# A change to a kernel

A Trainium2 kernel in raw Bass for eight cores. Each change is traced through the code before it is run; then its result is given, and at the end why.

## The inputs

From the reference program:

~~~python
D_MODEL = 1024
BATCH = 1
SEQ = 512
DEPTH = 2
N_Q_HEADS = 16
N_KV_HEADS = 2
HEAD_DIM = 64
Q_PER_KV = N_Q_HEADS // N_KV_HEADS
WINDOW = 128
ATTN_BLOCK = 128
ROPE_THETA = 500000.0
ROT_DIM = HEAD_DIM // 4
SGU_WIDTH = 1024
SGU_GROUPS = 8
SGU_GROUP_DIM = SGU_WIDTH // SGU_GROUPS
SGU_CHUNK = 128
FFN_DIM = 2816
CONV_WIDTH = 3
NORM_EPS = 1e-6
Q_END = N_Q_HEADS * HEAD_DIM
K_END = Q_END + N_KV_HEADS * HEAD_DIM
V_END = K_END + N_KV_HEADS * HEAD_DIM
Z_END = V_END + 2 * SGU_WIDTH
IN_COLS = Z_END + 2 * D_MODEL
kernel_name = "hybrid_gmlp_swa_sink_convffn_adaln"
_drawn_inputs = setup_inputs
def setup_inputs(seed: int = 0) -> dict:
    key = jax.random.key(seed)
    ks = jax.random.split(key, 24)
    L, D = DEPTH, D_MODEL
    nrm = lambda k, shape, s: jax.random.normal(k, shape, jnp.float32) * s
    offsets = jax.random.randint(ks[2], (BATCH, 1), 0, 2048, dtype=jnp.int32)
    return {
        "x": nrm(ks[0], (BATCH, SEQ, D), 1.0),
        "c": nrm(ks[1], (BATCH, D), 1.0),
        "positions": offsets + jnp.arange(SEQ, dtype=jnp.int32)[None, :],
        "ada_w": nrm(ks[3], (L, D, 6 * D), D ** -0.5),
        "ada_b": nrm(ks[4], (L, 6 * D), 0.02),
        "norm1_w": 1.0 + nrm(ks[5], (L, D), 0.05),
        "w_in": nrm(ks[6], (L, D, IN_COLS), D ** -0.5),
        "attn_sinks": nrm(ks[7], (L, N_Q_HEADS), 0.5),
        "sgu_ln_w": 1.0 + nrm(ks[8], (L, SGU_WIDTH), 0.05),
        "sgu_ln_b": nrm(ks[9], (L, SGU_WIDTH), 0.02),
        "sgu_w": nrm(ks[10], (L, SGU_GROUPS, SGU_CHUNK, SGU_CHUNK), SGU_CHUNK ** -0.5),
        "sgu_b": 1.0 + nrm(ks[11], (L, SGU_GROUPS, SGU_CHUNK), 0.05),
        "proj_a": nrm(ks[12], (L, SGU_WIDTH, D), SGU_WIDTH ** -0.5),
        "proj_b": nrm(ks[13], (L, N_Q_HEADS * HEAD_DIM, D), (N_Q_HEADS * HEAD_DIM) ** -0.5),
        "w_out": nrm(ks[14], (L, D, D), D ** -0.5),
        "norm2_w": 1.0 + nrm(ks[15], (L, D), 0.05),
        "ffn_w_gate": nrm(ks[16], (L, D, FFN_DIM), D ** -0.5),
        "ffn_w_up": nrm(ks[17], (L, D, FFN_DIM), D ** -0.5),
        "ffn_conv_w": nrm(ks[18], (L, CONV_WIDTH, FFN_DIM), CONV_WIDTH ** -0.5),
        "ffn_conv_b": nrm(ks[19], (L, FFN_DIM), 0.01),
        "ffn_w_down": nrm(ks[20], (L, FFN_DIM, D), FFN_DIM ** -0.5),
        "final_norm_w": 1.0 + nrm(ks[21], (D,), 0.05),
    }
def setup_inputs(seed=0):
    import zlib
    import numpy as np
    out = dict(_drawn_inputs(seed))
    spreads = {}
    factors = {'attn_sinks': 8.0, 'sgu_ln_w': 3.954, 'sgu_ln_b': 8.0, 'sgu_b': 2.833, 'ffn_conv_b': 8.0}
    for name, (base, spread) in spreads.items():
        noise = np.random.default_rng([zlib.crc32(name.encode()), seed]).standard_normal(out[name].shape)
        drawn = base * np.exp(spread * noise) if base else spread * noise
        out[name] = __import__('jax').numpy.asarray(drawn.astype(out[name].dtype))
    for name, factor in factors.items():
        out[name] = (out[name] * factor).astype(out[name].dtype)
    return out
~~~

## The kernel

This version passes the check below. Parts that the changes do not touch are left out, as marked.

~~~python
import math
from contextlib import ExitStack
import numpy as np
import concourse.bass as bass
from concourse import mybir
from concourse.alu_op_type import AluOpType as ALU
F32 = mybir.dt.float32
F32R = mybir.dt.float32r
I32 = mybir.dt.int32
ACT = mybir.ActivationFunctionType
P = 128
D = 1024
S = 512
DEPTH = 2
HEADS = 16
KV_HEADS = 2
HD = 64
ROT = HD // 4
WINDOW = 128
THETA = 500000.0
SGU = 1024
GROUPS = 8
CHUNK = 128
FFN = 2816
CONV = 3
EPS = 1e-6
DT = D // P
FT = FFN // P
Q_END = HEADS * HD
K_END = Q_END + KV_HEADS * HD
V_END = K_END + KV_HEADS * HD
U_END = V_END + SGU
Z_END = U_END + SGU
BC = 2 * P
CORES = 8
OWN = S // CORES
HALO = CONV - 1
COLS_X = OWN + DEPTH * (HALO + WINDOW)
# ... lines 39 to 41 left out
NI = [COLS_X - i for i in IN0]
NM = [COLS_X - m for m in MAIN0]
NO = [COLS_X - o for o in OUT0]
def rows_of(n):
    return [min(P, n - b) for b in range(0, n, P)]
KEY_ROWS = [rows_of(n) for n in NI]
Q_ROWS = [rows_of(n) for n in NM]
NM0, KB0 = NM[0], len(KEY_ROWS[0])
MIXES = sum(2 * len(q) for q in Q_ROWS)
MASKS = sum(len(q) for q in Q_ROWS)
C_IDENT = 0
C_VALID = C_IDENT + P
C_MASK = C_VALID + COLS_X
C_MIX = C_MASK + MASKS * 2 * P
C_END = C_MIX + MIXES * P
V_FREQ, V_SIGN, V_ROT, V_ADAB = range(4)
V_N1, V_N2, V_CW = (V_ADAB + n * DT for n in (6, 7, 8))
V_CB = V_CW + CONV * FT
V_LAYER = V_CB + FT - V_ADAB
V_FN = V_ADAB + DEPTH * V_LAYER
V_END_COLS = V_FN + DT
MAGIC = 1.5 * 2.0 ** 23
TWO_PI = 2.0 * math.pi
# ... lines 65 to 67 left out
PI_IN = float(np.nextafter(np.float32(math.pi), np.float32(0)))
NEG = -1.0e30
SEGS = [(k, min(k + DT, FT)) for k in range(0, FT, DT)]
ADA_GROUPS = 6 * DEPTH
ADA_FIRST = 2
ADA_TILES = (ADA_GROUPS - ADA_FIRST) * DT
SH1, SC1, G1, SH2, SC2, G2 = range(6)
RING, SPLIT, ADA_RING = 5, 4, 6
HI_AHEAD, LO_AHEAD = 3, 2
IDLE_SUM, IDLE_NORM = 6, 14
UNITS = [DT * len(q) for q in Q_ROWS]
HALVED = (("ZV", "G", "UP", "D"), ())
ADA_DOTS = {"U": (0, 1, 1, 1), "ZV": (2,) * 4, "GA": (3, 4, 3, 4), "GB": (4, 3, 4, 3), "PA": (2, 3, 2, 3),
            "PB": (2,) * 4, "G": (0, 0) + (0, 1) * 4 + (0,), "UP": (0,) + (1,) * 10, "D": (3, 3, 3, 0)}
class User:
    def __init__(self, kind, l, i, blocks):
        self.kind, self.l, self.i, self.blocks = kind, l, i, blocks
        self.steps = []
def schedule():
    users, blocks, tiles = [], [], []
    waiting = list(range(ADA_FIRST, ADA_GROUPS))
    def add(kind, l, i, parts=0, kts=(DT,)):
        mine = []
        for n in range(parts):
            mine.append(len(blocks))
            blocks.append((l, kind, i * parts + n if parts > 1 else i, kts[n % len(kts)]))
            dots = ADA_DOTS.get(kind, (0,) * 11)[i] if l == 0 else 0
            if kind == "D":
                dots = dots * (n + 1) // parts - dots * n // parts
            for _ in range(dots):
                tiles.append(len(blocks) - 1 + LO_AHEAD)
        users.append(User(kind, l, i, mine))
        if parts:
            add_sums(l)
    def add_sums(l):
        while waiting and len(tiles) >= DT * (waiting[0] - ADA_FIRST + 1) \
                and len(blocks) > tiles[DT * (waiting[0] - ADA_FIRST + 1) - 1]:
            users.append(User("ADA", l, waiting.pop(0), []))
    def add_norm(l, i):
        add("RMS", l, i)
        if i:
            add_sums(l)
        add("NORM", l, i)
    for l in range(DEPTH):
        add_norm(l, 2 * l)
        add("KV", l, 0, 1)
        for kind in ("U", "ZV", "Q"):
            for i in range(4):
                add(kind, l, i, 1)
        for i in range(4):
            add("MIX", l, i)
            add("GA", l, i, 1)
        for kind in ("GB", "PA", "PB", "O"):
            for i in range(4):
                add(kind, l, i, 1)
# ... lines 123 to 140 left out
        after = next(p for p, u in enumerate(users) if u.l == l and u.kind == "PB")
        spans.append(range(mine[0] - 1, max(mine[-1] + 1, after)))
    for p, u in enumerate(users):
        slots = range(2) if any(p in span for span in spans) else range(4)
        u.p, u.slot = p, None
        if u.kind not in ("NORM", "ADA"):
            u.slot = min(slots, key=lambda n: last_use[n])
            u.nth, u.prev = used[u.slot], last_use[u.slot]
            u.upper = used[2:]
            used[u.slot] += 1
            last_use[u.slot] = p
        u.t = counts.setdefault(("T", u.l), 0)
        u.aux = counts.setdefault("aux", 0)
        if u.kind in ("RMS", "MIX"):
            counts["aux"] += 1
        elif joined(u) or turned(u):
            counts[("T", u.l)] += 1
    return users, blocks, tiles
def halved(l, kind):
    return kind in HALVED[l]
def joined(u):
    return halved(u.l, u.kind) and u.kind in ("G", "UP")
def turned(u):
    return u.l == DEPTH - 1 and u.kind in ("UP", "D")
def upright(u):
    return u.kind == "ZV" and not halved(u.l, "ZV")
def put_off(u):
    return joined(u) and u.kind == "UP" and u.i < FT // 2 - 1
def parts_ahead(u, ahead):
    return [b + ahead for b in u.blocks] if u is not None else []
class Chain:
    def __init__(self, eng, sem):
        self.eng, self.sem, self.n = eng, sem, 0
    def count(self, ins):
        ins.then_inc(self.sem, 1)
        self.n += 1
    def link(self, ins):
        self.count(ins)
        self.eng.wait_ge(self.sem, self.n)
def trunk_kernel(nc, x, positions, consts, cols, cond, weights, ada0, ada, sinks, ln, mixw, mixb, out):
# ... lines 181 to 184 left out
    first_b = {(l, kind, i): b for b, (l, kind, i, _) in reversed(list(enumerate(blocks)))}
    pieces = [b for b, (l, kind, _, _) in enumerate(blocks) if halved(l, kind)]
    offsets = np.cumsum([0] + [P * kt * BC for _, _, _, kt in blocks]).tolist()
    def place(name, shape, dtype, offset):
        return nc.alloc_sbuf_tensor_at(name, shape, dtype, offset=offset)
    o = [192]
    def at(name, shape, dtype):
        t = place(name, shape, dtype, o[0])
        o[0] += -(-4 * int(np.prod(shape[1:])) // 32) * 32
        return t
    X = at("X", [P, DT, COLS_X], F32)
    shared = o[0]
    block_bytes = 4 * DT * BC
    h_at = o[0]
    o[0] += 4 * DT * 2 * NI[0]
    H = [place(f"H{l}", [P, DT, 2, NI[l]], F32R, h_at) for l in range(DEPTH)]
    mixers = o[0]
    HF, YS, YA, GA, GB, LN, MIXB, FF, VT, M = ([] for _ in range(10))
    for l in range(DEPTH):
        o[0] = mixers
        HF.append(at(f"HF{l}", [P, DT, NI[l]], F32))
        after_h = o[0]
        YS.append(at(f"YS{l}", [P, DT, NM[l]], F32))
        one = 4 * DT * NM[l]
        YA.append(place(f"YA{l}", [P, DT, NM[l]], F32, h_at))
        GA.append(place(f"GA{l}", [P, DT, NM[l]], F32, h_at + 2 * one))
        if l == 0:
            MIXB.append(place(f"MIXB{l}", [P, GROUPS, NM[l]], F32, h_at + one))
            LN.append(place(f"LN{l}", [P, 2, SGU], F32, h_at + 2 * one))
            assert 2 * one + 4 * 2 * SGU <= 4 * DT * 2 * NI[l]
        if halved(l, "D"):
            FF.append(place(f"FF{l}", [P, FT, 2, NO[l]], F32R, mixers))
        else:
            FF.append(place(f"FF{l}", [P, FT, NO[l]], F32, after_h))
        values = o[0]
        M.append(at(f"M{l}", [P, DT, NM[l]], F32))
        GB.append(at(f"GB{l}", [P, DT, NM[l]], F32))
        VT.append(place(f"VT{l}", [P, len(KEY_ROWS[l]), SGU], F32, values))
        o[0] = max(o[0], values + 4 * len(KEY_ROWS[l]) * SGU,
                   mixers + 4 * FT * 2 * NO[l] if halved(l, "D") else after_h + 4 * FT * NO[l])
        if l == 0:
            mixers_end = o[0]
    mixers_free, o[0] = o[0], mixers_end
    ln_at = o[0]
    LN.append(at("LN1", [P, 2, SGU], F32))
    MIXB.append(at("MIXB1", [P, GROUPS, NM[1]], F32))
    MIXW = at("MIXW", [P, GROUPS, CHUNK], F32)
    MWM = at("MWM", [P, 4, 2, CHUNK], F32)
    in_h = 4 * DT * 2 * NI[0] // (4 * D)
    ADA0 = [place(f"ADA0{j}", [P, D], F32, h_at + 4 * D * j if j < in_h else mixers + 4 * DT * NI[0] + 4 * D * (j - in_h))
            for j in range(ADA_FIRST * DT)]
    assert mixers + 4 * DT * NI[0] + 4 * D * (ADA_FIRST * DT - in_h) <= o[0] + 4 * DT * NM0
    CV = place("CV", [P, 2, 2, NO[0]], F32, o[0])
    QF = at("QF", [P, DT, NM0], F32)
    assert len(tiles) == ADA_TILES
    ada_at = o[0]
    ADA = at("ADA", [P, ADA_RING, D], F32)
    wh_at = o[0]
    WH = at("WH", [P, SPLIT, DT, BC], F32R)
    w_at, slot_from, ada_slots = [], [], []
    for n in range(RING):
        w_at.append(o[0])
        slot_from.append(None)
        o[0] += block_bytes
    last_down = first_b[(1, "KV", 0)] - 1
    for offset, end, after in ((h_at + 4 * DT * 2 * NI[1], h_at + 4 * DT * 2 * NI[0], first_b[(0, "UP", FT // 2 - 1)]),
                               (mixers_free, ln_at, last_down),
                               (wh_at, wh_at + SPLIT * block_bytes, pieces[-1]),
                               (ada_at, ada_at + 4 * ADA_RING * D, tiles[-1] - LO_AHEAD)):
        offset = -(-offset // 32) * 32
        while offset + block_bytes <= end:
            if offset >= ada_at and offset < ada_at + 4 * ADA_RING * D:
                ada_slots.append(len(w_at))
# ... lines 258 to 260 left out
    WS = [place(f"WS{n}", [P, DT, BC], F32, offset) for n, offset in enumerate(w_at)]
    WL = [place(f"WL{n}", [P, DT, BC], F32R, offset) for n, offset in enumerate(w_at)]
    w_slot, w_after, w_count = [], [], []
    for b in range(len(blocks)):
        slot = min((n for n, a in enumerate(slot_from) if a is None or a < b), key=lambda n: -1 if slot_from[n] is None else slot_from[n])
# ... lines 266 to 272 left out
        while w_after[b + 1] is None or w_after[b + 1] <= used - LO_AHEAD - 2:
            b += 1
        tile_load.append(b)
    COND = at("COND", [P, D], F32)
    ADA_SUM = at("ADA_SUM", [P, ADA_GROUPS * DT], F32)
    KP = at("KP", [P, KV_HEADS, NI[0]], F32)
    VF = at("VF", [P, KB0, P], F32)
    over = o[0]
    SM = at("SM", [P, 2, 2, 2 * P + 1], F32)
    PT = at("PT", [P, 2, 2, P], F32)
    VRAW = place("VRAW", [P, COLS_X], F32, over)
    FIN = place("FIN", [P, DT, OWN], F32, over)
    CROW = place("CROW", [P, D], F32, over)
    NAT = at("NAT", [P, P], F32)
    LOSB = at("LOSB", [P, 2, NM0], F32)
    POS, POSF = place("POS", [P, COLS_X], I32, o[0] - 4 * 2 * NM0), place("POSF", [P, COLS_X], F32, o[0])
    ACC = place("ACC", [P, COLS_X], F32, o[0])
    TMP = at("TMP", [P, 2, NM0], F32)
    T3 = place("T3", [P, COLS_X], F32, o[0])
    SQ = at("SQ", [P, 2, COLS_X], F32)
    RMS = at("RMS", [P, COLS_X], F32)
    COS = at("COS", [P, COLS_X], F32)
    SIN = at("SIN", [P, COLS_X], F32)
    CST = at("CST", [P, C_END], F32)
    COL = at("COL", [P, V_END_COLS], F32)
    ONES = at("ONES", [P, P], F32)
    MOD = at("MOD", [P, DEPTH, 6 * DT], F32)
    SINK = at("SINK", [P, DEPTH, DT, KV_HEADS], F32)
    WSC = at("WSC", [P, DT], F32)
    EPSC = at("EPSC", [P, 1], F32)
    ROOT = at("ROOT", [P, 1], F32)
    MX = at("MX", [P, 2, 2], F32)
    NMX = at("NMX", [P, 2, 2], F32)
    DEN = at("DEN", [P, 2, 2], F32)
    RDEN = at("RDEN", [P, 2, 2], F32)
    BN = at("BN", [P, KB0, 24], F32)
    MV = at("MV", [P, KB0, 2], F32)
    SD = at("SD", [P, KB0], F32)
    RSV = at("RSV", [P, KB0], F32)
    assert o[0] <= nc.sbuf_usable_end, (o[0], nc.sbuf_usable_end)
    IDENT = CST[:, C_IDENT:C_IDENT + P]
    def column(l, c):
        return COL[:, l * V_LAYER + c:l * V_LAYER + c + 1]
    def mod_cols(l, group):
        return MOD[:, l, group * DT:(group + 1) * DT]
    def attn_mask(l, qb):
        c = C_MASK + (l * len(Q_ROWS[0]) + qb) * 2 * P
        return CST[:, c:c + 2 * P]
    def mix_mask(l, qb, kb):
        c = C_MIX + (l * 2 * len(Q_ROWS[0]) + 2 * qb + kb) * P
        return CST[:, c:c + P]
    def unit(l, w):
        t, qb = divmod(w, len(Q_ROWS[l]))
        return t, qb, Q_ROWS[l][qb], KEY_ROWS[l][qb:qb + 2]
    UNIT0 = [sum(UNITS[:l]) for l in range(DEPTH)]
    with ExitStack() as ctx:
        def sem(name):
            return ctx.enter_context(nc.semaphore(name))
        PS = ctx.enter_context(nc.psum_tensor("PS", [P, 8, 512], F32))
        S_BANK, T_BANK, O_BANK = 4, 6, 7
        w_loaded = [sem(f"w_loaded{n}") for n in range(len(WS))]
        w_hi, w_lo, w_done = sem("w_hi"), sem("w_lo"), sem("w_done")
        bank_free = [sem(f"bank_free{n}") for n in range(4)]
        aux_done = sem("aux_done")
# ... lines 337 to 339 left out
        cond_in, cond_ready, ada0_sum, mod_ready = sem("cond_in"), sem("cond_ready"), sem("ada0_sum"), sem("mod_ready")
        ada_loaded = [sem(f"ada_loaded{n}") for n in range(ADA_RING)]
        ada_sum = sem("ada_sum")
        sq_ready, sq_added = sem("sq_ready"), sem("sq_added")
        xn_ready, wsc_ready = sem("xn_ready"), sem("wsc_ready")
        nt_scaled, h_pre, h_hi, h_plain, h_ready = sem("nt_scaled"), sem("h_pre"), sem("h_hi"), sem("h_plain"), sem("h_ready")
        k_rope, v_raw, v_trans = sem("k_rope"), sem("v_raw"), sem("v_trans")
        ln_var, ln_root, vn_ready = (sem(n) for n in ("ln_var", "ln_root", "vn_ready"))
        ln_in, mix_in, mw_ready = sem("ln_in"), sem("mix_in"), sem("mw_ready")
        y_ready = sem("y_ready")
        q_ready, s_ready, nm_ready, p_ready = sem("q_ready"), sem("s_ready"), sem("nm_ready"), sem("p_ready")
        pn_ready, pt_ready, pt_copied = sem("pn_ready"), sem("pt_ready"), sem("pt_copied")
        o_ready, ya_ready = sem("o_ready"), sem("ya_ready")
        m_ready = sem("m_ready")
        cv_pre, cv_silu, f_hi, f_ready = sem("cv_pre"), sem("cv_silu"), sem("f_hi"), sem("f_ready")
        cols_in, rest_in, const_in, masks_in, pos_in, x_in, sinks_in = (
            sem(n) for n in ("cols_in", "rest_in", "const_in", "masks_in", "pos_in", "x_in", "sinks_in"))
# ... lines 357 to 360 left out
        block = ctx.enter_context(nc.Block())
        def free(u):
            return bank_free[u.slot]
        def wait_freed(eng, u):
            eng.wait_ge(bank_free[u.slot], u.nth + 1)
        def wait_mod(eng, n):
            eng.wait_ge(mod_ready, groups.index(n) + 1)
        def user(kind, l, i):
            return by_name[kind, l, i]
        def result(u):
            if turned(u):
                return PS[:, 2 * u.slot + 1, 0:P].rearrange("p (a n) -> p a n", a=2)
            return PS[:, 2 * u.slot:2 * u.slot + 2, 0:NM[u.l]]
        def wait_result(eng, u):
            if joined(u):
                eng.wait_ge(t_sum, u.t + 1)
            elif turned(u):
                eng.wait_ge(t_turned, u.t + 1)
            else:
                eng.wait_ge(w_done, u.blocks[-1] + 1)
        def wait_loaded(eng, b):
            eng.wait_ge(w_loaded[w_slot[b]], 16 * w_count[b])
        def wait_lo(eng, b):
            eng.wait_ge(w_lo, pieces.index(b) + 1)
        def piece(b):
            return pieces.index(b) % SPLIT
        def wait_f(eng, l, i):
            if halved(l, "D"):
                eng.wait_ge(f_ready, FT // 2 * l + i + 1)
            else:
                wait_freed(eng, user("UP", l, i))
        def norm_start(nn):
            return OUT0[-1] if nn == 2 * DEPTH else IN0[nn // 2] if nn % 2 == 0 else MAIN0[nn // 2]
        def norm_aux(nn):
            return aux_of[("RMS", min(nn // 2, DEPTH - 1), nn)]
        @block.sync
        def _(sp):
            def load_weights(b):
                sp.dma_start(WS[w_slot[b]][:, 0:blocks[b][3]], weights[offsets[b]:offsets[b + 1]]
                             .rearrange("(p k n) -> p k n", p=P, k=blocks[b][3])).then_inc(w_loaded[w_slot[b]], 16)
            sp.dma_start(CROW[0:1, :], cond).then_inc(cond_in, 16)
            for k in range(DT):
                for j in (SC1 * DT + k, SH1 * DT + k):
                    sp.dma_start(ADA0[j][:], ada0[j]).then_inc(ada0_in[j], 16)
                if k == 1:
                    sp.dma_start(X[:], x).then_inc(x_in, 16)
                if k == DT // 2:
                    load_weights(0)
                    sp.dma_start(CST[:, 0:C_VALID], consts[:, 0:C_VALID]).then_inc(const_in, 16)
            for b, (l, kind, i, kt) in enumerate(blocks):
                if b == 0:
                    continue
                if (l, kind, i) == (0, "GA", 0):
                    sp.wait_ge(w_done, first_b[0, "ZV", 3] + 1)
                    sp.dma_start(LN[0][:], ln[0:1].to_broadcast([P, 2, SGU])).then_inc(ln_in, 16)
                    sp.dma_start(MIXB[0][:], mixb[0:1, :, 0:NM[0]].to_broadcast([P, GROUPS, NM[0]])).then_inc(mix_in, 16)
                    sp.dma_start(MIXW[:], mixw[0]).then_inc(mix_in, 16)
                if (l, kind, i, b) == (0, "D", 0, first_b[0, "D", 0]):
                    sp.wait_ge(w_done, first_b[0, "O", 3] + 1)
                    sp.wait_ge(mw_ready, 4)
                    sp.dma_start(LN[1][:], ln[1:2].to_broadcast([P, 2, SGU])).then_inc(ln_in, 16)
                    sp.dma_start(MIXB[1][:], mixb[1:2, :, 0:NM[1]].to_broadcast([P, GROUPS, NM[1]])).then_inc(mix_in, 16)
                    sp.dma_start(MIXW[:], mixw[1]).then_inc(mix_in, 16)
                for t in range(ADA_TILES):
                    if tile_load[t] == b:
                        if t >= ADA_RING:
                            sp.wait_ge(ada_sum, t - ADA_RING + 1)
                        sp.dma_start(ADA[:, t % ADA_RING], ada[t]).then_inc(ada_loaded[t % ADA_RING], 16)
                if w_after[b] is not None:
                    sp.wait_ge(w_done, w_after[b] + 1)
                if w_slot[b] in ada_slots and w_count[b] == 1:
                    sp.wait_ge(ada_sum, ADA_TILES)
                load_weights(b)
                if b == first_b[0, "U", 3]:
                    sp.dma_start(COL[:, V_N2:], cols[:, V_N2:]).then_inc(rest_in, 16)
                    sp.dma_start(CST[:, C_VALID:], consts[:, C_VALID:]).then_inc(masks_in, 16)
                    sp.dma_start(SINK[:].rearrange("p l t h -> p (l t h)"), sinks.to_broadcast([P, DEPTH * HEADS])).then_inc(sinks_in, 16)
            sp.wait_ge(fin_ready, DT)
            sp.dma_start(out, FIN[:]).then_inc(out_stored, 16)
            sp.wait_ge(out_stored, 16)
        @block.tensor
        def _(pe):
            mm = nc.tensor.matmul
            def take(u):
                if u.nth:
                    pe.wait_ge(bank_free[u.slot], u.nth)
            def second(u):
                if u is None:
                    return
                if u.kind == "KV":
                    pe.wait_ge(const_in, 16)
                    pe.wait_ge(v_raw, u.l + 1)
                    for kb, rows in enumerate(KEY_ROWS[u.l]):
                        ins = nc.tensor.transpose(PS[0:rows, 2 * u.slot + 1, kb * P:(kb + 1) * P],
                                                  VRAW[:, kb * P:kb * P + rows], IDENT)
                    ins.then_inc(v_trans, 1)
                elif upright(u):
                    pe.wait_ge(z_curved, u.i + 1)
                    for a in range(2):
                        for kb, rows in enumerate(KEY_ROWS[u.l]):
                            ins = nc.tensor.transpose(PS[0:rows, 2 * u.slot + a, BC + kb * P:BC + (kb + 1) * P],
                                                      CV[:, u.i % 2, a, kb * P:kb * P + rows], IDENT)
                    ins.then_inc(z_turned, 1)
                elif turned(u):
                    pe.wait_ge(n_copied, u.t + 1)
                    nc.tensor.transpose(PS[:, 2 * u.slot + 1, 0:P], NAT[:], IDENT).then_inc(t_turned, 1)
# ... lines 467 to 480 left out
            def transposes(l, w):
                t, qb, q, rows = unit(l, w)
                n = UNIT0[l] + w
                pe.wait_ge(pn_ready, n + 1)
                if n:
                    pe.wait_ge(pt_copied, n)
                for kb in range(2):
                    for h in range(KV_HEADS):
                        c = (2 * kb + h) * P
                        ins = nc.tensor.transpose(PS[0:rows[kb], T_BANK, c:c + q],
                                                  SM[0:q, n % 2, h, kb * P:kb * P + rows[kb]], IDENT[0:q, 0:q])
                ins.then_inc(pt_ready, 1)
# ... lines 493 to 506 left out
            def middle(u, before):
                second(before)
                for w in u.steps:
                    if 0 <= w - 2 < UNITS[u.l]:
                        transposes(u.l, w - 2)
                    if 0 <= w - 3 < UNITS[u.l]:
                        outputs(u.l, w - 3)
# ... lines 514 to 569 left out
            def idle_work(u, count):
                for _ in range(count):
                    mm(PS[:, 2 * u.slot + 1, 0:P], ONES[:], ONES[:], start=True, stop=True)
            def never(k):
                pass
# ... lines 575 to 582 left out
            for u in users:
# ... lines 584 to 593 left out
                if u.kind == "RMS":
# ... lines 595 to 604 left out
                    mm(PS[:, 2 * s, 0:n], ONES[:], SQ[:, 0, 0:n], start=False, stop=False)
                    mm(PS[:, 2 * s, 0:n], ONES[:], SQ[:, 1, 0:n], start=False, stop=True).then_inc(aux_done, 1)
                    if 0 < i < 2 * DEPTH:
                        idle_work(u, IDLE_NORM)
                elif u.kind == "KV":
                    plain(u, HF[l], 0, NI[l], lambda k: pe.wait_ge(h_plain, DT * l + k + 1), before)
                elif upright(u):
                    plain(u, HF[l], 0, NI[l], never, before)
                elif u.kind == "ZV":
# ... lines 614 to 618 left out
                    for kb, rows in enumerate(KEY_ROWS[l]):
# ... lines 620 to 623 left out
                            mm(dst, xh, WH[:, w, k, :], start=k == 0, stop=False)
                            mm(dst, xh, WL[w_slot[b]][:, k, :], start=False, stop=False)
                            ins = mm(dst, xl, WH[:, w, k, :], start=False, stop=k == DT - 1)
                        if kb == len(KEY_ROWS[l]) - 2:
                            middle(u, before)
                    ins.then_inc(w_done, 1)
                elif u.kind == "MIX":
                    pe.wait_ge(vn_ready, sum(len(r) for r in KEY_ROWS[:l + 1]))
                    pe.wait_ge(mw_ready, 4 * l + i + 1)
                    for g in range(2):
                        for qb, q in enumerate(Q_ROWS[l]):
                            for kb in range(2):
                                r = slice(0, KEY_ROWS[l][qb + kb])
                                ins = mm(PS[:, 2 * s + g, qb * P:qb * P + q], VT[l][r, qb + kb, (2 * i + g) * P:(2 * i + g + 1) * P],
                                         MWM[r, 2 * qb + kb, g, 0:q], start=kb == 0, stop=kb == 1)
                    ins.then_inc(aux_done, 1)
                    middle(u, before)
                elif u.kind in ("U", "Q", "GA", "GB"):
                    plain(u, HF[l], MAIN0[l] - IN0[l], NM[l], never, before)
                elif u.kind == "PA":
                    plain(u, YS[l], 0, NM[l], lambda k: pe.wait_ge(y_ready, 4 * l + k // 2 + 1) if i == 0 and k % 2 == 0 else None, before)
                elif u.kind == "PB":
                    if i == 0:
                        pe.wait_ge(ya_ready, UNIT0[l] + UNITS[l])
                    plain(u, YA[l], 0, NM[l], never, before)
                elif u.kind == "O":
                    plain(u, M[l], 0, NM[l], lambda k: pe.wait_ge(m_ready, 4 * l + k // 2 + 1) if i == 0 and k % 2 == 0 else None, before)
                elif turned(u) and u.kind == "UP":
                    by_rows(u, HF[l], OUT0[l] - IN0[l], never, before)
                elif turned(u):
                    by_rows(u, FF[l], 0, lambda k: wait_f(pe, l, k // 2) if i == 0 and k % 2 == 0 else None, before)
                elif u.kind in ("G", "UP"):
                    c0 = MAIN0[l] if u.kind == "G" or halved(l, "UP") else OUT0[l]
# ... lines 657 to 665 left out
        def _(act):
            A = nc.scalar.activation
            def hi(b):
                if b >= len(blocks):
                    return
                kt = blocks[b][3]
                if b not in pieces:
                    return
                wait_loaded(act, b)
                if pieces.index(b) >= SPLIT:
                    act.wait_ge(w_done, pieces[pieces.index(b) - SPLIT] + 1)
                A(WH[:, piece(b), 0:kt], WS[w_slot[b]][:, 0:kt], ACT.Copy).then_inc(w_hi, 1)
            def squares(nn, k):
                c0 = norm_start(nn)
                if k >= 2:
                    act.wait_ge(sq_added, nn * (DT - 2) + k - 1)
                A(SQ[:, k % 2, 0:COLS_X - c0], X[:, k, c0:], ACT.Square).then_inc(sq_ready, 1)
# ... lines 683 to 702 left out
            def consume(u):
# ... lines 704 to 709 left out
                elif u.kind == "NORM":
# ... lines 711 to 714 left out
                    if i % 2 == 0:
                        if i:
                            wait_mod(act, 6 * l + SH1)
                        for k in range(DT):
                            if not i:
                                act.wait_ge(ada0_sum, 2 * k + 2)
                                act.wait_ge(wsc_ready, k + 1)
                            act.wait_ge(xn_ready, DT * l + k + 1)
                            A(HF[l][:, k], HF[l][:, k], ACT.Identity, bias=mod_cols(l, SH1)[:, k:k + 1],
                              scale=WSC[:, k:k + 1]).then_inc(h_plain, 1)
                    else:
                        for k in range(DT):
                            act.wait_ge(h_pre, k + 1)
                            A(H[l][:, k, 0, c0 - IN0[l]:], HF[l][:, k, c0 - IN0[l]:], ACT.Copy).then_inc(h_hi, 1)
                elif u.kind == "KV" and halved(l, "ZV"):
                    for k in range(DT):
                        act.wait_ge(h_plain, DT * l + k + 1)
                        A(H[l][:, k, 0, :], HF[l][:, k], ACT.Copy).then_inc(h_hi, 1)
                elif u.kind == "ZV" and not upright(u):
                    act.wait_ge(w_done, u.blocks[0] + 1)
                    for kb, rows in enumerate(KEY_ROWS[l]):
                        ins = A(VT[l][0:rows, kb, i * BC:(i + 1) * BC],
                                PS[0:rows, 2 * u.slot + kb // 2, (kb % 2) * BC:(kb % 2 + 1) * BC], ACT.Gelu)
                    ins.then_inc(free(u), 1)
                elif u.kind == "U":
                    wait_result(act, u)
                    A(YS[l][:, two], result(u), ACT.Gelu).then_inc(free(u), 1)
                elif u.kind == "Q" and i == 0:
                    act.wait_ge(ln_var, l + 1)
                    A(SD[:], MV[:, :, 1], ACT.Sqrt, bias=EPSC[:, 0:1]).then_inc(ln_root, 1)
                elif u.kind in ("GA", "GB"):
                    wait_result(act, u)
                    if u.kind == "GB" and i == 0:
                        act.wait_ge(y_ready, 4 * (l + 1))
                    A((GA if u.kind == "GA" else GB)[l][:, two, 0:n], result(u), ACT.Tanh, scale=0.5).then_inc(free(u), 1)
                elif u.kind in ("O", "D"):
                    wait_freed(act, u)
# ... lines 752 to 765 left out
            def late(u):
                if u is not None and u.kind in ("G", "UP"):
                    n = NO[u.l]
                    c = CV[:, u.i % 2, :, 0:n]
                    wait_freed(act, u)
                    if u.kind == "G":
                        A(c, c, ACT.Silu).then_inc(cv_silu, 1)
                    elif halved(u.l, "D"):
                        A(FF[u.l][:, 2 * u.i:2 * u.i + 2, 0, 0:n], c, ACT.Copy).then_inc(f_hi, 1)
            def exponentials(l, w):
                t, qb, q, rows = unit(l, w)
                n, kw = UNIT0[l] + w, sum(rows)
                act.wait_ge(nm_ready, n + 1)
                for h in range(KV_HEADS):
                    c = SM[0:q, n % 2, h, 0:kw + 1]
                    ins = A(c, c, ACT.Exp, bias=NMX[0:q, n % 2, h:h + 1], accum_out=DEN[0:q, n % 2, h:h + 1])
                ins.then_inc(p_ready, 1)
            def prob_copy(l, w):
                t, qb, q, rows = unit(l, w)
                n = UNIT0[l] + w
                act.wait_ge(pt_ready, n + 1)
                if n:
                    act.wait_ge(o_ready, n)
                for kb in range(2):
                    src = PS[0:rows[kb], T_BANK, 2 * kb * P:2 * (kb + 1) * P].rearrange("p (h q) -> p h q", h=2)
                    ins = A(PT[0:rows[kb], kb, :, 0:q], src[:, :, 0:q], ACT.Copy)
                ins.then_inc(pt_copied, 1)
            def attn_out(l, w):
                t, qb, q, rows = unit(l, w)
                n = UNIT0[l] + w
                act.wait_ge(o_ready, n + 1)
                A(YA[l][:, t, qb * P:qb * P + q], PS[:, O_BANK, 0:q], ACT.Copy).then_inc(ya_ready, 1)
# ... lines 798 to 845 left out
        def _(dve):
# ... lines 847 to 849 left out
            def lo(b):
                if b >= len(blocks):
                    return
                kt = blocks[b][3]
                if b in pieces:
                    dve.wait_ge(w_hi, pieces.index(b) + 1)
                    v.tensor_tensor(WL[w_slot[b]][:, 0:kt], WS[w_slot[b]][:, 0:kt], WH[:, piece(b), 0:kt],
                                    ALU.subtract).then_inc(w_lo, 1)
                for t in range(ADA_TILES):
                    if tiles[t] == b:
                        ada_dot(t)
            def ada_dot(t):
                tile, n = ADA[:, t % ADA_RING], ADA_FIRST * DT + t
                dve.wait_ge(ada_loaded[t % ADA_RING], 16 * (t // ADA_RING + 1))
                v.tensor_tensor_reduce(tile, tile, COND[:], 1.0, 0.0, ALU.mult, ALU.add,
                                       accum_out=ADA_SUM[:, n:n + 1]).then_inc(ada_sum, 1)
            def add_square(nn, k):
                m = COLS_X - norm_start(nn)
                dve.wait_ge(sq_ready, nn * DT + k + 1)
                if k == 0:
                    if nn:
                        dve.wait_ge(aux_done, norm_aux(nn - 1) + 1)
                    v.tensor_copy(ACC[:, 0:m], SQ[:, 0, 0:m]).then_inc(sq_added, 1)
                else:
                    dve.wait_ge(sq_added, nn * (DT - 2) + k)
                    v.tensor_tensor(ACC[:, 0:m], ACC[:, 0:m], SQ[:, k % 2, 0:m], ALU.add).then_inc(sq_added, 1)
            def norm_tile(u, k):
                l, c0 = u.l, norm_start(u.i)
                tile = HF[l][:, k, c0 - IN0[l]:]
                if u.i % 2:
                    v.scalar_tensor_tensor(tile, X[:, k, c0:], WSC[:, k:k + 1], RMS[:, 0:COLS_X - c0],
                                           ALU.mult, ALU.mult).then_inc(nt_scaled, 1)
                else:
                    v.tensor_tensor(tile, X[:, k, c0:], RMS[:, 0:COLS_X - c0], ALU.mult).then_inc(xn_ready, 1)
            def norm_ahead(u):
                second = u.i % 2
                wait_mod(dve, 6 * u.l + 3 * second + 1)
                weight = COL[:, u.l * V_LAYER + (V_N2 if second else V_N1):][:, 0:DT]
                if u.i == 1:
                    dve.wait_ge(rest_in, 16)
                link(v.scalar_tensor_tensor(WSC[:], mod_cols(u.l, 3 * second + 1), 1.0, weight, ALU.add, ALU.mult))
# ... lines 891 to 909 left out
                def shift_valid(k):
                    tile = HF[l][:, k, c0 - IN0[l]:]
                    dve.wait_ge(nt_scaled, DT * l + k + 1)
                    v.scalar_tensor_tensor(tile, tile, mod_cols(l, SH2)[:, k:k + 1], CST[:, C_VALID + c0:C_VALID + COLS_X],
                                           ALU.add, ALU.mult).then_inc(h_pre if whole else h_ready, 1)
# ... lines 915 to 923 left out
            def add_halves(u):
                if joined(u):
                    n = NM[u.l]
                    dve.wait_ge(t_copied, u.t + 1)
                    r = PS[:, 2 * u.slot:2 * u.slot + 2, 0:n]
                    v.tensor_tensor(r, r, LOSB[:, :, 0:n], ALU.add).then_inc(t_sum, 1)
            def rotate(src, c0, rot, dst):
                half = ROT // 2
                n = COLS_X - c0
                v.stream_shuffle(rot, src, [(p + half) % ROT if p < ROT else p for p in range(32)])
                cos, sin = COS[:, c0:], SIN[:, c0:]
                if len(src.shape) == 3:
                    cos, sin = (t.rearrange("p (o n) -> p o n", o=1).to_broadcast([P, 2, n]) for t in (cos, sin))
                return v.tensor_tensor(dst, src, cos, ALU.mult), sin
            def consume(u):
# ... lines 939 to 999 left out
                elif u.kind == "Q":
# ... lines 1001 to 1007 left out
                    ins, sin = rotate(result(u), MAIN0[l], rot, q)
                    ins.then_inc(free(u), 1)
                    wait_freed(dve, u)
                    link(v.tensor_tensor(rot, rot, sin, ALU.mult))
                    v.tensor_tensor(q, q, rot, ALU.add).then_inc(q_ready, 1)
                    if i == 0:
                        dve.wait_ge(ln_root, l + 1)
                        link(v.reciprocal(RSV[:], SD[:]))
                        dve.wait_ge(ln_in, 16 * (l + 1))
                    if i < len(KEY_ROWS[l]):
                        layer_norm(l, i)
                elif u.kind == "MIX":
                    dve.wait_ge(aux_done, u.aux + 1)
                    dve.wait_ge(mix_in, 32 * (l + 1))
                    if i == 0:
                        wait_freed(dve, user("U", l, 3))
                        dve.wait_ge(q_ready, 4 * (l + 1))
                    if 4 * l + i:
                        dve.wait_ge(y_ready, 4 * l + i)
                    y = TMP[:, :, 0:n]
                    v.tensor_tensor(y, PS[:, 2 * s:2 * s + 2, 0:n], MIXB[l][:, two, 0:n], ALU.add).then_inc(free(u), 1)
                    wait_freed(dve, u)
                    v.tensor_tensor(YS[l][:, two], y, YS[l][:, two], ALU.mult).then_inc(y_ready, 1)
                elif u.kind in ("PA", "PB"):
                    g = (GA if u.kind == "PA" else GB)[l]
                    wait_result(dve, u)
                    wait_freed(dve, user("GA" if u.kind == "PA" else "GB", l, i))
                    v.scalar_tensor_tensor(g[:, two, 0:n], g[:, two, 0:n], 1.0, result(u), ALU.add, ALU.mult).then_inc(free(u), 1)
                    if u.kind == "PB":
                        wait_freed(dve, u)
                        v.tensor_tensor(M[l][:, two], GA[l][:, two, 0:n], GB[l][:, two, 0:n], ALU.add).then_inc(m_ready, 1)
                elif u.kind in ("O", "D"):
                    mixer = u.kind == "O"
# ... lines 1041 to 1076 left out
            def layer_norm(l, kb):
                r = KEY_ROWS[l][kb]
                vt = VT[l][0:r, kb, :]
                link(v.scalar_tensor_tensor(vt, vt, MV[0:r, kb, 0:1], LN[l][0:r, 0, :], ALU.subtract, ALU.mult))
                v.scalar_tensor_tensor(vt, vt, RSV[0:r, kb:kb + 1], LN[l][0:r, 1, :], ALU.mult, ALU.add).then_inc(vn_ready, 1)
# ... lines 1082 to 1110 left out
            def normalise(l, w):
                t, qb, q, rows = unit(l, w)
                n, kw = UNIT0[l] + w, sum(rows)
                dve.wait_ge(p_ready, n + 1)
                link(v.reciprocal(RDEN[0:q, n % 2, :], DEN[0:q, n % 2, :]))
                for h in range(KV_HEADS):
                    c = SM[0:q, n % 2, h, 0:kw]
                    ins = v.tensor_scalar(c, c, RDEN[0:q, n % 2, h:h + 1], None, ALU.mult)
                ins.then_inc(pn_ready, 1)
# ... lines 1120 to 1185 left out
        def _(pool):
            g_ = nc.gpsimd
            chain = Chain(pool, pool_chain)
            link = chain.link
            def mix_weights(l, i):
                if i == 0:
                    pool.wait_ge(masks_in, 16)
                    pool.wait_ge(mix_in, 32 * (l + 1))
                if i or l:
                    pool.wait_ge(aux_done, aux_of[("MIX", l if i else l - 1, (i - 1) % 4)] + 1)
                for qb, q in enumerate(Q_ROWS[l]):
                    for kb in range(2):
                        r = KEY_ROWS[l][qb + kb]
                        ins = g_.tensor_tensor(MWM[0:r, 2 * qb + kb, :, 0:q], MIXW[0:r, 2 * i:2 * i + 2, 0:q],
                                              mix_mask(l, qb, kb)[0:r, 0:q].rearrange("p (o q) -> p o q", o=1)
                                              .to_broadcast([r, 2, q]), ALU.mult)
                ins.then_inc(mw_ready, 1)
            g_.memset(KP[HD:P, 0, :], 0.0).then_inc(kp_zero, 1)
            pool.wait_ge(kp_zero, 1)
            g_.memset(KP[0:HD, 1, :], 0.0).then_inc(kp_zero, 1)
            pool.wait_ge(kp_zero, 2)
            for b, (l, kind, i, kt) in enumerate(blocks):
                if (kind, i) == ("Q", 1):
                    mix_weights(l, 0)
                elif kind == "GA" and i < 3:
                    mix_weights(l, i + 1)
def core_constants(core):
    c = np.zeros((P, C_END), np.float32)
# ... lines 1214 to 1229 left out
def rotation_columns():
    inv = (np.float32(THETA) ** (-np.arange(0, ROT, 2, dtype=np.float32) / np.float32(ROT))).astype(np.float32)
    d = np.arange(P) % HD
    freq = np.where(d < ROT, inv[d % (ROT // 2)], 0.0)
    sign = np.where(d < ROT // 2, -1.0, np.where(d < ROT, 1.0, 0.0))
    return np.stack([freq, sign, np.where(d < ROT, -2.0, 0.0)], axis=1).astype(np.float32)
def by_column(a):
    return np.ascontiguousarray(np.asarray(a).reshape(-1, P).T)
# ... lines 1238 to 1241 left out
    for l, kind, i, kt in schedule()[1]:
# ... lines 1243 to 1251 left out
        elif kind in ("GA", "GB"):
# ... lines 1253 to 1260 left out
        elif kind in ("G", "UP"):
# ... lines 1262 to 1268 left out
def kernel(**inputs):
# ... lines 1270 to 1288 left out
    for core in range(CORES):
# ... lines 1290 to 1295 left out
        mixw, mixb = [], []
# ... lines 1297 to 1310 left out
    args = [nc.dram_tensor(n, in_maps[0][n].shape, mybir.dt.from_np(in_maps[0][n].dtype), kind="ExternalInput").ap()
            for n in order]
    args.append(nc.dram_tensor("out", (P, DT, OWN), F32, kind="ExternalOutput").ap())
# ... lines 1314 to 1318 left out
~~~

## The check

Each version is built for the chip and then run in the instruction-level simulator with its race detector on. The run must end, and the outputs must be finite and agree with the reference within bounds. A version can fail by a data race, a semaphore race, a deadlock, NaN or inf, wrong values, a read of memory that it has not written, or a refusal by the build. The simulator fills memory that was never written with NaN and refuses most reads of bytes that still belong to an earlier tile.

## Change 1, to the kernel above

~~~diff
--- before.py
+++ after.py
@@ -72,7 +72,7 @@
 ADA_FIRST = 2
 ADA_TILES = (ADA_GROUPS - ADA_FIRST) * DT
 SH1, SC1, G1, SH2, SC2, G2 = range(6)
-RING, SPLIT, ADA_RING = 5, 4, 6
+RING, SPLIT, ADA_RING = 6, 4, 6
 HI_AHEAD, LO_AHEAD = 3, 2
 IDLE_SUM, IDLE_NORM = 6, 14
 UNITS = [DT * len(q) for q in Q_ROWS]
@@ -113,6 +113,9 @@
         add("KV", l, 0, 1)
         for kind in ("U", "ZV", "Q"):
             for i in range(4):
+                if kind == "Q" and i < 2:
+                    for n in range(2):
+                        add("TAB", l, 2 * i + n)
                 add(kind, l, i, 1)
         for i in range(4):
             add("MIX", l, i)
@@ -151,7 +154,7 @@
             last_use[u.slot] = p
         u.t = counts.setdefault(("T", u.l), 0)
         u.aux = counts.setdefault("aux", 0)
-        if u.kind in ("RMS", "MIX"):
+        if u.kind in ("RMS", "MIX", "TAB"):
             counts["aux"] += 1
         elif joined(u) or turned(u):
             counts[("T", u.l)] += 1
@@ -208,10 +211,9 @@
         one = 4 * DT * NM[l]
         YA.append(place(f"YA{l}", [P, DT, NM[l]], F32, h_at))
         GA.append(place(f"GA{l}", [P, DT, NM[l]], F32, h_at + 2 * one))
-        if l == 0:
-            MIXB.append(place(f"MIXB{l}", [P, GROUPS, NM[l]], F32, h_at + one))
-            LN.append(place(f"LN{l}", [P, 2, SGU], F32, h_at + 2 * one))
-            assert 2 * one + 4 * 2 * SGU <= 4 * DT * 2 * NI[l]
+        MIXB.append(place(f"MIXB{l}", [P, GROUPS, NM[l]], F32, h_at + one))
+        LN.append(place(f"LN{l}", [P, 2, SGU], F32, h_at + 2 * one))
+        assert 2 * one + 4 * 2 * SGU <= 4 * DT * 2 * NI[l]
         if halved(l, "D"):
             FF.append(place(f"FF{l}", [P, FT, 2, NO[l]], F32R, mixers))
         else:
@@ -225,9 +227,9 @@
         if l == 0:
             mixers_end = o[0]
     mixers_free, o[0] = o[0], mixers_end
-    ln_at = o[0]
-    LN.append(at("LN1", [P, 2, SGU], F32))
-    MIXB.append(at("MIXB1", [P, GROUPS, NM[1]], F32))
+    ROWS = at("ROWS", [P, 2 * SGU // 4 + 2 * NM0], F32)
+    PICK = at("PICK", [P, 4, P], F32)
+    VF = at("VF", [P, KB0, P], F32)
     MIXW = at("MIXW", [P, GROUPS, CHUNK], F32)
     MWM = at("MWM", [P, 4, 2, CHUNK], F32)
     in_h = 4 * DT * 2 * NI[0] // (4 * D)
@@ -248,7 +250,7 @@
         o[0] += block_bytes
     last_down = first_b[(1, "KV", 0)] - 1
     for offset, end, after in ((h_at + 4 * DT * 2 * NI[1], h_at + 4 * DT * 2 * NI[0], first_b[(0, "UP", FT // 2 - 1)]),
-                               (mixers_free, ln_at, last_down),
+                               (mixers_free, mixers_end, last_down),
                                (wh_at, wh_at + SPLIT * block_bytes, pieces[-1]),
                                (ada_at, ada_at + 4 * ADA_RING * D, tiles[-1] - LO_AHEAD)):
         offset = -(-offset // 32) * 32
@@ -276,7 +278,6 @@
     COND = at("COND", [P, D], F32)
     ADA_SUM = at("ADA_SUM", [P, ADA_GROUPS * DT], F32)
     KP = at("KP", [P, KV_HEADS, NI[0]], F32)
-    VF = at("VF", [P, KB0, P], F32)
     over = o[0]
     SM = at("SM", [P, 2, 2, 2 * P + 1], F32)
     PT = at("PT", [P, 2, 2, P], F32)
@@ -310,6 +311,7 @@
     SD = at("SD", [P, KB0], F32)
     RSV = at("RSV", [P, KB0], F32)
     assert o[0] <= nc.sbuf_usable_end, (o[0], nc.sbuf_usable_end)
+    print("SLACK", nc.sbuf_usable_end - o[0], len(w_at))
     IDENT = CST[:, C_IDENT:C_IDENT + P]
     def column(l, c):
         return COL[:, l * V_LAYER + c:l * V_LAYER + c + 1]
@@ -345,7 +347,7 @@
         nt_scaled, h_pre, h_hi, h_plain, h_ready = sem("nt_scaled"), sem("h_pre"), sem("h_hi"), sem("h_plain"), sem("h_ready")
         k_rope, v_raw, v_trans = sem("k_rope"), sem("v_raw"), sem("v_trans")
         ln_var, ln_root, vn_ready = (sem(n) for n in ("ln_var", "ln_root", "vn_ready"))
-        ln_in, mix_in, mw_ready = sem("ln_in"), sem("mix_in"), sem("mw_ready")
+        rows_in, pick_set, mix_in, mw_ready = sem("rows_in"), sem("pick_set"), sem("mix_in"), sem("mw_ready")
         y_ready = sem("y_ready")
         q_ready, s_ready, nm_ready, p_ready = sem("q_ready"), sem("s_ready"), sem("nm_ready"), sem("p_ready")
         pn_ready, pt_ready, pt_copied = sem("pn_ready"), sem("pt_ready"), sem("pt_copied")
@@ -398,6 +400,11 @@
             def load_weights(b):
                 sp.dma_start(WS[w_slot[b]][:, 0:blocks[b][3]], weights[offsets[b]:offsets[b + 1]]
                              .rearrange("(p k n) -> p k n", p=P, k=blocks[b][3])).then_inc(w_loaded[w_slot[b]], 16)
+            def load_rows(l):
+                n = 2 * SGU // 4
+                sp.dma_start(ROWS[0:4, 0:n], ln[l].rearrange("a (b n) -> (a b) n", b=2)).then_inc(rows_in, 16)
+                sp.dma_start(ROWS[0:4, n:n + 2 * NM[l]].rearrange("p (g n) -> p g n", g=2),
+                             mixb[l, :, 0:NM[l]].rearrange("(a g) n -> a g n", g=2)).then_inc(rows_in, 16)
             sp.dma_start(CROW[0:1, :], cond).then_inc(cond_in, 16)
             for k in range(DT):
                 for j in (SC1 * DT + k, SH1 * DT + k):
@@ -410,16 +417,14 @@
             for b, (l, kind, i, kt) in enumerate(blocks):
                 if b == 0:
                     continue
-                if (l, kind, i) == (0, "GA", 0):
-                    sp.wait_ge(w_done, first_b[0, "ZV", 3] + 1)
-                    sp.dma_start(LN[0][:], ln[0:1].to_broadcast([P, 2, SGU])).then_inc(ln_in, 16)
-                    sp.dma_start(MIXB[0][:], mixb[0:1, :, 0:NM[0]].to_broadcast([P, GROUPS, NM[0]])).then_inc(mix_in, 16)
+                if (l, kind, i) == (0, "U", 2):
+                    load_rows(0)
+                if (l, kind, i) == (0, "Q", 0):
                     sp.dma_start(MIXW[:], mixw[0]).then_inc(mix_in, 16)
                 if (l, kind, i, b) == (0, "D", 0, first_b[0, "D", 0]):
                     sp.wait_ge(w_done, first_b[0, "O", 3] + 1)
                     sp.wait_ge(mw_ready, 4)
-                    sp.dma_start(LN[1][:], ln[1:2].to_broadcast([P, 2, SGU])).then_inc(ln_in, 16)
-                    sp.dma_start(MIXB[1][:], mixb[1:2, :, 0:NM[1]].to_broadcast([P, GROUPS, NM[1]])).then_inc(mix_in, 16)
+                    load_rows(1)
                     sp.dma_start(MIXW[:], mixw[1]).then_inc(mix_in, 16)
                 for t in range(ADA_TILES):
                     if tile_load[t] == b:
@@ -627,6 +632,17 @@
                         if kb == len(KEY_ROWS[l]) - 2:
                             middle(u, before)
                     ins.then_inc(w_done, 1)
+                elif u.kind == "TAB":
+                    if i == 0:
+                        pe.wait_ge(rows_in, 32 * (l + 1))
+                        pe.wait_ge(pick_set, 1)
+                    for a in range(2):
+                        row, c0, n = (2 * i + a, 0, 2 * SGU // 4) if i < 2 else (2 * i + a - 4, 2 * SGU // 4, 2 * NM[l])
+                        ins = mm(PS[:, 2 * s + a, 0:n], PICK[0:4, row, :], ROWS[0:4, c0:c0 + n], start=True, stop=True)
+                    ins.then_inc(aux_done, 1)
+                    second(before)
+                    before = None
+                    continue
                 elif u.kind == "MIX":
                     pe.wait_ge(vn_ready, sum(len(r) for r in KEY_ROWS[:l + 1]))
                     pe.wait_ge(mw_ready, 4 * l + i + 1)
@@ -735,6 +751,14 @@
                     for kb, rows in enumerate(KEY_ROWS[l]):
                         ins = A(VT[l][0:rows, kb, i * BC:(i + 1) * BC],
                                 PS[0:rows, 2 * u.slot + kb // 2, (kb % 2) * BC:(kb % 2 + 1) * BC], ACT.Gelu)
+                    ins.then_inc(free(u), 1)
+                elif u.kind == "TAB":
+                    act.wait_ge(aux_done, u.aux + 1)
+                    if i < 2:
+                        ins = A(LN[l][:, i].rearrange("p (a n) -> p a n", a=2), PS[:, 2 * u.slot:2 * u.slot + 2, :], ACT.Copy)
+                    else:
+                        ins = A(MIXB[l][:, 4 * i - 8:4 * i - 4, :].rearrange("p (a g) n -> p a (g n)", a=2),
+                                PS[:, 2 * u.slot:2 * u.slot + 2, 0:2 * n], ACT.Copy)
                     ins.then_inc(free(u), 1)
                 elif u.kind == "U":
                     wait_result(act, u)
@@ -1013,13 +1037,15 @@
                     if i == 0:
                         dve.wait_ge(ln_root, l + 1)
                         link(v.reciprocal(RSV[:], SD[:]))
-                        dve.wait_ge(ln_in, 16 * (l + 1))
+                        wait_freed(dve, user("TAB", l, 0))
+                        wait_freed(dve, user("TAB", l, 1))
                     if i < len(KEY_ROWS[l]):
                         layer_norm(l, i)
                 elif u.kind == "MIX":
                     dve.wait_ge(aux_done, u.aux + 1)
-                    dve.wait_ge(mix_in, 32 * (l + 1))
                     if i == 0:
+                        wait_freed(dve, user("TAB", l, 2))
+                        wait_freed(dve, user("TAB", l, 3))
                         wait_freed(dve, user("U", l, 3))
                         dve.wait_ge(q_ready, 4 * (l + 1))
                     if 4 * l + i:
@@ -1190,7 +1216,7 @@
             def mix_weights(l, i):
                 if i == 0:
                     pool.wait_ge(masks_in, 16)
-                    pool.wait_ge(mix_in, 32 * (l + 1))
+                    pool.wait_ge(mix_in, 16 * (l + 1))
                 if i or l:
                     pool.wait_ge(aux_done, aux_of[("MIX", l if i else l - 1, (i - 1) % 4)] + 1)
                 for qb, q in enumerate(Q_ROWS[l]):
@@ -1200,6 +1226,8 @@
                                               mix_mask(l, qb, kb)[0:r, 0:q].rearrange("p (o q) -> p o q", o=1)
                                               .to_broadcast([r, 2, q]), ALU.mult)
                 ins.then_inc(mw_ready, 1)
+            pool.wait_ge(const_in, 16)
+            g_.tensor_copy(PICK[0:4], IDENT[0:4, 0:4].rearrange("p (r o) -> p r o", o=1).to_broadcast([4, 4, P])).then_inc(pick_set, 1)
             g_.memset(KP[HD:P, 0, :], 0.0).then_inc(kp_zero, 1)
             pool.wait_ge(kp_zero, 1)
             g_.memset(KP[0:HD, 1, :], 0.0).then_inc(kp_zero, 1)
~~~

### Trace

1. The hunks in order.
- `RING` 5→6: one more 8192-byte weight slot.
- `schedule()`: four `TAB` users per layer, two before each of Q0 and Q1; each takes an aux count.
- `MIXB[l]`, `LN[l]` are placed over the H area for both layers.
- `LN1`, `MIXB1` leave the linear area; `ROWS` and `PICK` enter it, and `VF` moves there.
- The extra weight-slot range ends at `mixers_end`.
- `SLACK` print.
- Semaphores: `ln_in` goes; `rows_in`, `pick_set` come.
- SP: `load_rows(0)` before block U2, MIXW(0) before Q0, `load_rows(1)` before D0.
- PE: TAB matmuls from `PICK`/`ROWS`. ACT: copies into LN/MIXB.
- DVE waits on the TAB bank frees; Pool waits `16 * (l + 1)` on `mix_in`.
- Pool start: waits `const_in`, then writes `PICK`.

2. Sizes. `COLS_X` = 64 + 2·130 = 324. With each layer shedding WINDOW then HALO, NI = [324, 194], NM = [196, 66], NO = [194, 64] (the offsets' lines are left out; KEY_ROWS gives 3 and 2 row blocks). X: 192 + 10368 = 10560 = `h_at`. H: 20736 bytes, so `mixers` = 31296. Layer 0 ends at max(60480, 60224, 31296 + 34144) = 65440 = `mixers_end`. Layer 1 ends at 47808 = `mixers_free`.

3. Does LN1 fit over H? one = 4·8·66 = 2112. MIXB1 is at h_at+2112..4224, LN1 at 4224..12416. The assertion asks 12416 <= 64·194 = 12416: it holds exactly. The weight slot in this area starts at h_at+12416, so it touches LN1 only at the boundary. Closed.

4. GA over LN. ACT writes GA from h_at+2·one, where LN is read by `layer_norm`. PE's MIX waits for all `vn_ready` before the GA matmuls, and ACT waits for the GA result. By the page on TensorE, matmuls complete in program order. Closed in both layers. TAB's ACT copy over H0 waits for `aux_done`, counted by a matmul after ZV3, the last printed H0 reader before it. Closed.

5. TAB indices. i=0: rows 0,1 are the two halves of ln weight, 512 columns each, one bank each. i=1: rows 2,3. i=2: rows 0,1 at column 512, 2·196 = 392 columns, into MIXB[0][:, 0:4]; i=3: rows 2,3 into 4:8. `mixb` rows "(a g)" with g=2 give the same groups. Operands are fp32 on 4 partitions from partition 0; each output fits a 2 KiB bank. For layer 1, 132 columns. Correct. The PE's `take` for TAB is in left-out lines.

6. Linear area. ROWS: (512 + 392)·4 = 3616, at 65440..69056. PICK: 2048, at 69056..71104. VF 1536 to 72640, MIXW to 76736, MWM to 80832. This is where `ADA0` is laid: in_h = 20736 // 4096 = 5; tile j>=5 is at 41664 + 4096·(j−5). The end is 41664 + 11·4096 = 86720, and the assertion allows 80832 + 6272 = 87104. The build assertion passes, but the overlay covers ROWS and PICK.

7. Which tiles? j=10: 62144..66240; j=11: 66240..70336; j=12: 70336..74432. ROWS lies over tiles 10 and 11; PICK lies over tiles 11 and 12. All tiles are [P, D], so partitions 0 to 3 are included.

8. Who touches tiles 11 and 12 at the start? SP issues ADA0 pairs (8+k, k). Tile 11 goes at k=3, tile 12 at k=4. Then at k == DT//2 = 4 it issues block 0 and the IDENT DMA with `const_in`. The consumer of the tiles is behind left-out lines, but `ada0_in[j]` signals each tile separately, and `ada0_sum` feeds the first norm.

9. Does `const_in` order PICK behind them? Pool does `pool.wait_ge(const_in, 16)` and then `g_.tensor_copy(PICK[0:4], ...)`. No wait on `ada0_in[11]`, `ada0_in[12]` or `ada0_sum` precedes it; the Pool block's start is fully printed from `mix_weights` on. Could the DMA order serve, as the IDENT DMA is issued last? The Trainium skill's page on DMA says completion is not FIFO per issuing engine, and only the full semaphore count shows that a given DMA landed. The dot on tile 12 and the write of `PICK` are unordered either way. Even a landed tile still has to be read by the dot against COND. The race is present on every schedule, because no edge exists.

10. ROWS too. `load_rows(0)` runs at b for (0,"U",2), which is block 3 (KV, U0, U1, U2). With 6 ring slots whose `slot_from` is None, early loads have no earlier user to wait for, and no wait stands in `load_rows`. The DMA writes ROWS over tiles 10 and 11 with no wait on `ada0_sum`. SP issues blocks 1 to 3 without a printed wait, so this is a second unordered overlap of the same kind. Before the change, the front buffers under ADA0 were LN1, MIXB1 and MIXW, loaded after `w_done` of ZV3 or O3, which stand behind the norm and so behind the dots.

11. VF and MIXW. VF over tile 12 is written from transposed V, after KV, hence after the norm. MIXW(0) at block 9 now lacks the ZV3 wait; it lies on tiles 12 and 13, but with the six ring slots taken, loads from block 6 on should reuse slots and wait for `w_done` (the exact table is partly left out), which is after the first norm. Probably ordered.

12. Mix semaphores. `mix_in` now gets 16 per layer, matched by Pool's `16 * (l + 1)`. `rows_in` gets 32 per layer, matched by PE's `32 * (l + 1)`; layer 1's rows are issued after O3 of layer 0, later than TAB(0) reads on PE. Closed.

13. Space. QF to 87104, ADA to 111680, WH to 144448, six ring slots to 193600, COND 197696, ADA_SUM 198080, KP 200672, SM 204800, PT 206848, NAT 207360, LOSB 208928, TMP 210496, SQ 213088, RMS/COS/SIN 217024, CST (1988 columns) 224992, COL 226272, ONES, MOD, SINK 227296, the seven small ones 227520, BN to RSV 227904. Active size is 229376, leaving 1472. The old total was 3552 less, 224352, already past 208 KiB, so the 16 KiB scratch cannot be reserved in full. The exact `sbuf_usable_end` is not printed; a refusal remains possible but less likely.

14. Weighing. The sum probably fits. The fault met first is Pool's PICK write over ADA0 tiles 11 and 12, whose dots nothing orders with it; ROWS over tiles 10 and 11 follows. The race detector should report a data race at the start of the run, before any value is compared. A space refusal is the lesser alternative.

Verdict before the run: it fails with a data race (chance of passing: 4 in 100).

### Result

The version failed with a data race.

~~~text
RaceCondition: Single-core race (core 0)
WRITE(PICK_73) without proper synchronization with prior op WRITE(ADA011_88) which is DVE instruction #28, but this WRITE is only synchronized with DVE instructions through #0.
Prior Instruction I-5989 : DVE TENSOR_TENSOR_REDUCE wait:S[ada0_in11]>=16 out=[dt.float32@ADA011_88_set:[[1024, 128], [1, 1024]], dt.float32@ADA_SUM_130_set+11:[[96, 128], [1, 1]]] in=[dt.float32@ADA011_88_set:[[1024, 128], [1, 1024]], dt.float32@COND_129_set:[[1024, 128], [1, 1024]], dt.float32@COL_149_set+14:[[315, 128], [1, 1]], 1] isa_opcode=174 verify=True op_name=TENSOR_TENSOR_REDUCE rd1_en=True subdim=0 shape=CustomDveShape.TTSS imm2=0.0 row=1 perf_max=0 stateful=False 
Current Instruction I-7412 :  PL TensorCopy wait:S[const_in]>=16 out=[dt.float32@PICK_73_set:[[512, 4], [1, 512]]] in=[dt.float32@CST_148_set:[[1988, 4], [1, 4], [0, 128]]]  update:S[pick_set]++1
~~~

## Trying a fix

Steps 7 to 9 found it: WRITE(PICK_73), held only by const_in, covers part of ADA011_88 while DVE instruction #28 writes that tile. Pool knows DVE only through #0. Step 10 gives the same slip for ROWS; both writes need the completed layer-0 norm.

~~~diff
--- before.py
+++ after.py
@@ -418,7 +418,7 @@
                 if b == 0:
                     continue
-                if (l, kind, i) == (0, "U", 2):
+                if (l, kind, i) == (0, "Q", 0):
+                    sp.wait_ge(h_plain, DT)
                     load_rows(0)
-                if (l, kind, i) == (0, "Q", 0):
                     sp.dma_start(MIXW[:], mixw[0]).then_inc(mix_in, 16)
                 if (l, kind, i, b) == (0, "D", 0, first_b[0, "D", 0]):
@@ -1227,10 +1227,11 @@
                                               .to_broadcast([r, 2, q]), ALU.mult)
                 ins.then_inc(mw_ready, 1)
-            pool.wait_ge(const_in, 16)
-            g_.tensor_copy(PICK[0:4], IDENT[0:4, 0:4].rearrange("p (r o) -> p r o", o=1).to_broadcast([4, 4, P])).then_inc(pick_set, 1)
             g_.memset(KP[HD:P, 0, :], 0.0).then_inc(kp_zero, 1)
             pool.wait_ge(kp_zero, 1)
             g_.memset(KP[0:HD, 1, :], 0.0).then_inc(kp_zero, 1)
             pool.wait_ge(kp_zero, 2)
+            pool.wait_ge(const_in, 16)
+            pool.wait_ge(h_plain, DT)
+            g_.tensor_copy(PICK[0:4], IDENT[0:4, 0:4].rearrange("p (r o) -> p r o", o=1).to_broadcast([4, 4, P])).then_inc(pick_set, 1)
             for b, (l, kind, i, kt) in enumerate(blocks):
                 if (kind, i) == ("Q", 1):
~~~

The eighth `h_plain` follows `ada0_sum` 16 and `wsc_ready` 8, hence the dots on tiles 10 to 12. `PICK`, `ROWS` and `MIXW` now follow it. The KP memsets still run first, and the layer-0 norm needs no block from Q0 on, so no cycle appears. Counts and space stay unchanged. The left-out handling of TAB by DVE and by the step lists is the main risk of a second fault. Chance of passing: 79 in 100.

The patched version passed the check.

The pass confirms that the recorded race is gone and that no other appears; the patched version was not run on a chip. It cures the fault and keeps the change. The `ROWS` hunk was not tested alone. The attempt's sentence "both writes need the completed layer-0 norm" asks too much: they need only the end of the dots. `ada0_sum` at 16 would be a nearer place if it counts the dots, but the lines that raise it are left out. The rows load loses its early start. The forecast's step from `ada0_sum` and `wsc_ready` to the dots rests on left-out lines.

## Why change 1 failed

The rule, which the message applies, is that two writes of the same bytes on different engines need a semaphore path. Before the change `LN1` lay on the bytes that `ROWS` and `PICK` now take, and its load waited for `w_done` of O3, behind the dots.

The Trainium skill's architecture overview calls unsynchronised access to the same memory a real hazard. On a chip, an early `PICK` write could spoil a tile and its sum, and a late dot could spoil `PICK` and the tables built from it. Which of these occurs depends on timing and is not run.

The trace in hindsight. Step 9 decided it. It speaks of the tile being read by the dot, and the message adds that the dot also writes it. The address sums of steps 6, 7 and 13 recount correctly.

The result settles step 13's doubt: the build accepted the space. Step 10's second overlap, `load_rows(0)` on tiles 10 and 11, was not reported by the run. The patched version orders that load as well, so no run shows it alone. The same wait also stands before the `MIXW` load, where step 11 had relied on slot reuse from a table that is partly left out. Steps 2, 5 and 8 also leaned partly on left-out lines.

To carry over. When a change puts new buffers into a region that start-up tiles overlay, compute the byte overlap and require each write of a new buffer over those bytes, by engine or DMA, to be ordered after the last use of the tiles that it overlaps, by its own wait or an explicit drain, or through a chain of waits. A wait on an unrelated DMA does not serve.
